# A change to a kernel

A Trainium2 kernel in Tile for eight cores. Each change is traced through the code before it is run; then its result is given, and at the end why.

## The inputs

From the reference program:

~~~python
D_MODEL = 1024
BATCH = 1
SEQ = 1024
DEPTH = 1
N_HEADS = 8
HEAD_DIM = 64
N_KV_HEADS = 2
GROUP = N_HEADS // N_KV_HEADS
ATTN_WIDTH = N_HEADS * HEAD_DIM
KV_WIDTH = 2 * N_KV_HEADS * HEAD_DIM
N_NSA_BRANCHES = 3
CMP_BLOCK = 32
CMP_STRIDE = 16
CMP_HIDDEN = 64
SEL_BLOCK = 64
SEL_TOP_N = 16
WINDOW = 512
Q_BLOCK = 128
POOL_GROUPS = 4
POOL_GROUP_DIM = 128
POOL_WIDTH = POOL_GROUPS * POOL_GROUP_DIM
POOL_WINDOWS = (2, 4, 8, 16)
N_MIXERS = 2
D_FF = 4 * D_MODEL
IN_WIDTH = ATTN_WIDTH + N_NSA_BRANCHES * KV_WIDTH + N_NSA_BRANCHES * N_HEADS + POOL_WIDTH + N_MIXERS * D_MODEL
EPS = 1e-6
NEG = -1e30
FORCE = 1e6
kernel_name = "nsa_pool_gated_hybrid"
_drawn_inputs = setup_float32
def setup_float32(seed: int = 0) -> dict:
    key = jax.random.key(0)
    ks = jax.random.split(key, 16)
    def nrm(k, shape, fan_in):
        return jax.random.normal(k, shape, jnp.float32) * (fan_in ** -0.5)
    def gain(k, shape):
        return 1.0 + 0.02 * jax.random.normal(k, shape, jnp.float32)
    return {
        "x": jax.random.normal(ks[0], (BATCH, SEQ, D_MODEL), jnp.float32),
        "norm1_g": gain(ks[1], (DEPTH, D_MODEL)),
        "w_in": nrm(ks[2], (DEPTH, D_MODEL, IN_WIDTH), D_MODEL),
        "cmp_pe": 0.02 * jax.random.normal(ks[3], (DEPTH, 2, CMP_BLOCK, HEAD_DIM), jnp.float32),
        "cmp_w1": nrm(ks[4], (DEPTH, 2, CMP_BLOCK, HEAD_DIM, CMP_HIDDEN), CMP_BLOCK * HEAD_DIM),
        "cmp_w2": nrm(ks[5], (DEPTH, 2, CMP_HIDDEN, HEAD_DIM), CMP_HIDDEN),
        "w_attn_proj": nrm(ks[6], (DEPTH, ATTN_WIDTH, D_MODEL), ATTN_WIDTH),
        "w_pool": nrm(ks[7], (DEPTH, POOL_GROUPS, POOL_GROUP_DIM, POOL_GROUP_DIM), POOL_GROUP_DIM),
        "pool_scale": gain(ks[8], (DEPTH, POOL_WIDTH)),
        "w_pool_proj": nrm(ks[9], (DEPTH, POOL_WIDTH, D_MODEL), POOL_WIDTH),
        "w_out": nrm(ks[10], (DEPTH, D_MODEL, D_MODEL), D_MODEL),
        "norm2_g": gain(ks[11], (DEPTH, D_MODEL)),
        "w_ff1": nrm(ks[12], (DEPTH, D_MODEL, D_FF), D_MODEL),
        "w_ff2": nrm(ks[13], (DEPTH, D_FF, D_MODEL), D_FF),
        "final_g": gain(ks[14], (D_MODEL,)),
    }
def setup_float32(seed=0):
    import zlib
    import numpy as np
    out = dict(_drawn_inputs(seed))
    spreads = {}
    factors = {'norm1_g': 4.742,
     'cmp_pe': 200.0,
     'pool_scale': 18.338,
     'norm2_g': 13.312,
     'final_g': 23.653}
    for name, (base, spread) in spreads.items():
        noise = np.random.default_rng([zlib.crc32(name.encode()), seed]).standard_normal(out[name].shape)
        drawn = base * np.exp(spread * noise) if base else spread * noise
        out[name] = __import__('jax').numpy.asarray(drawn.astype(out[name].dtype))
    for name, factor in factors.items():
        out[name] = (out[name] * factor).astype(out[name].dtype)
    return out
def setup_inputs():
    return {k: jnp.asarray(v).astype(jnp.bfloat16) for k, v in setup_float32(0).items()}
~~~

## The kernel

This version passes the check below. Parts that the changes do not touch are left out, as marked.

~~~python
from concourse import mybir
import concourse.bass as bass
from concourse.kernels.custom_comms.operand import DstId, remote_transfer
from concourse.libnrt import (
    TRN2_NUM_CORES_PER_NODE as NODE,
    PhysicalAddress,
    get_dma_mask_from_physical,
    logical_to_physical_core_id,
)
BF = mybir.dt.bfloat16
F32 = mybir.dt.float32
ALU = mybir.AluOpType
ACT = mybir.ActivationFunctionType
AX = mybir.AxisListType
ALL = [list(range(8))]
NEGM = -1e30
def input_shard_spec():
    return {"x": (None, ("core_a", "core_b", "hbm"), None)}
def kernel(tc, ins, outs):
    nc = tc.nc
    x_d = ins["x"][0]
    w_in_d = ins["w_in"][0].rearrange("(ko p) c -> p ko c", p=128)
    out_d = outs[0][0]
    from contextlib import ExitStack
    with ExitStack() as es:
        sb = es.enter_context(tc.sbuf_pool(name="sb", bufs=1))
        wp = es.enter_context(tc.sbuf_pool(name="wp", bufs=5))
        pb = es.enter_context(tc.psum_pool(name="pb", bufs=2))
        pm = es.enter_context(tc.psum_pool(name="pm", bufs=2))
        po = es.enter_context(tc.psum_pool(name="po", bufs=1))
        pf = es.enter_context(tc.psum_pool(name="pf", bufs=1))
        e1s = es.enter_context(ExitStack())
        e1 = e1s.enter_context(tc.sbuf_pool(name="e1", bufs=1))
        def big():
            return pb.tile([128, 1024], F32, name="big")
        def mm1(dt=F32):
            if dt == BF:
                return pm.tile([128, 1024], BF, name="mm1")
            return pm.tile([128, 512], F32, name="mm1")
        def one(pool, name, dt=F32):
            return pool.tile([128, 1024 if dt == BF else 512], dt, name=name)
        chain = []
        gate = []
        def sync_dep(inst, on, why):
            tc.add_manual_dep(inst.ins, on.ins.name,
                              mybir.DependencyInfo(mybir.DependencyClass.Sync, mybir.DependencyReason.DATA),
                              reason=why)
        def load(out, in_, depth=2):
            i = nc.sync.dma_start(out=out, in_=in_)
            if len(chain) >= depth:
                sync_dep(i, chain[-depth], "load pacing")
            if gate:
                sync_dep(i, gate.pop(), "exchange first")
            chain.append(i)
            return i
        pid = nc.gpsimd.partition_id()
        prev = nc.gpsimd.snap((pid + 7) % 8)
        nz = nc.gpsimd.snap((pid + 7) // 8)
        zeros = sb.tile([128, 512], BF, name="zeros")
        nc.vector.memset(zeros[:], 0.0)
        warm = sb.tile([128, 1], F32, name="warm")
        nc.scalar.activation(warm[:], zeros[:, 0:1], ACT.Tanh)
        x_sb = sb.tile([128, 1024], BF, name="x_sb")
        nc.sync.dma_start(out=x_sb[:], in_=x_d)
        gv = e1.tile([20, 128], BF, name="gv")
        nc.sync.dma_start(out=gv[0:8, :], in_=ins["norm1_g"][0].rearrange("(a b) -> a b", b=128))
        wa = e1.tile([128, 8, 1304], BF, name="wa")
# ... lines 68 to 71 left out
        pe_sb = e1.tile([32, 2, 64], BF, name="pe_sb")
        nc.sync.dma_start(out=pe_sb[:], in_=ins["cmp_pe"][0].rearrange("b l d -> l b d"))
        wpi = sb.tile([128, 8, 512], BF, name="wpi")
        load(wpi[:, 0:4, :], w_in_d[:, 0:4, 1304:1816], depth=3)
        w1 = sb.tile([128, 32, 64], BF, name="w1")
        w2 = sb.tile([128, 64], BF, name="w2")
        wt_ps = mm1()
        for _ in range(14):
            nc.tensor.matmul(wt_ps[:], lhsT=zeros[:, 0:128], rhs=zeros[:], start=True, stop=True)
        ident = sb.tile([128, 128], BF, name="ident")
        ones = sb.tile([128, 128], BF, name="ones")
        mhalf = sb.tile([128, 1], F32, name="mhalf")
        nc.gpsimd.memset(mhalf[:], -0.5)
        nc.gpsimd.memset(ones[:], 1.0)
        nc.gpsimd.affine_select(out=ident[:], in_=ones[:], pattern=[[-1, 128]], compare_op=ALU.is_equal,
                                fill=0.0, base=0, channel_multiplier=1)
        gT = sb.tile([128, 20], F32, name="gT")
# ... lines 89 to 91 left out
        def rms_rstd(src, name, pool):
            sq = pool.tile([128, 1024], BF, name="sq_junk")
            ss = pool.tile([128, 2], F32, name=f"ss_{name}")
            nc.scalar.activation(sq[:, 0:512], src[:, 0:512], ACT.Square, scale=1.0 / 32, accum_out=ss[:, 0:1])
            nc.vector.scalar_tensor_tensor(sq[:, 512:1024], src[:, 512:1024], 1.0 / 1024, src[:, 512:1024],
                                           op0=ALU.mult, op1=ALU.mult, accum_out=ss[:, 1:2])
            r = pool.tile([128, 1], F32, name=f"rs_{name}")
            nc.vector.tensor_scalar(r[:], ss[:, 0:1], ss[:, 1:2], 1e-6, op0=ALU.add, op1=ALU.add)
            nc.gpsimd.tensor_tensor(r[:], r[:], mhalf[:], op=ALU.pow)
            return r
        def norm_T(src, gcol, name, pool, hpool):
            r = rms_rstd(src, name, pool)
            xs = pool.tile([128, 1024], BF, name=f"xs_{name}")
            nc.vector.tensor_scalar(xs[:], src, r[:], None, op0=ALU.mult)
            hT = hpool.tile([128, 8, 128], BF, name=f"hT_{name}")
            ta = mm1(BF)[:, 0:640].rearrange("p (a b) -> p a b", a=5)
            tb = mm1(BF)[:, 0:384].rearrange("p (a b) -> p a b", a=3)
            for k in range(8):
                nc.tensor.transpose(ta[:, k, :] if k < 5 else tb[:, k - 5, :], xs[:, k * 128:(k + 1) * 128], ident[:])
            nc.vector.tensor_tensor(hT[:, 0:5, :], ta, gT[:, gcol:gcol + 5].unsqueeze(2).to_broadcast([128, 5, 128]),
                                    op=ALU.mult)
            for k in range(5, 8):
                nc.scalar.activation(hT[:, k, :], tb[:, k - 5, :], ACT.Copy, scale=gT[:, gcol + k:gcol + k + 1])
            return hT
        hT = norm_T(x_sb[:], 0, "n1", e1, sb)
        Tsend = e1.tile([64, 8, 3, 128], BF, name="Tsend")
        Csend = e1.tile([128, 8, 128], BF, name="Csend")
        Nsend = e1.tile([128, 8, 136], BF, name="Nsend")
        nc.gpsimd.memset(Nsend[:], 1.0)
        for s in range(8):
            nc.gpsimd.memset(Nsend[:, s, 133:134], 2.0 ** -(s + 1))
        def proj_T(t, n, cols):
            for k in range(8):
                nc.tensor.matmul(t[:, n * 128:(n + 1) * 128], lhsT=cols(k), rhs=hT[:, k, :],
                                 start=(k == 0), stop=(k == 7))
            return t[:, n * 128:(n + 1) * 128]
        def put(g, out, in_):
            return (nc.scalar.copy if g else nc.vector.tensor_copy)(out, in_)
        def cols(c):
            return lambda k: wa[:, k, c:c + 128]
        Cc = e1.tile([128, 2, 128], BF, name="Cc")
# ... lines 133 to 138 left out
        Kc = e1.tile([64, 2, 2, 128], BF, name="Kc")
# ... lines 140 to 158 left out
        gth = e1.tile([128, 24], F32, name="gth")
# ... lines 160 to 171 left out
        C = sb.tile([128, 8, 128], BF, name="C")
        N = sb.tile([128, 8, 136], BF, name="N")
        QK = sb.tile([128, 8, 3, 128], BF, name="QK")
        with tc.collective(replica_groups=ALL, shared_outs=[QK[0:64], C[:], N[:]], sems=3) as cc:
            pat = "R p S f -> S p R f"
            cc.remote_dma_broadcast_einops(C[:], Csend[:], remote_sem=cc.sems[0], rearrange=pat)
# ... lines 178 to 181 left out
            cc.wait_inc(cc.sems[0], 16, acquire=[C[:]])
            cc.wait_inc(cc.sems[2], 16, acquire=[QK[0:64]])
            cc.wait_inc(cc.sems[1], 16, acquire=[N[:]])
        gate.append(lastT)
        load(wpi[:, 4:8, :], w_in_d[:, 4:8, 1304:1816])
        gate.append(lastN)
        for b in range(2):
            load(w1[b * 64:(b + 1) * 64, :, :], ins["cmp_w1"][0, b].rearrange("l d h -> d l h"))
        load(w2[:], ins["cmp_w2"][0].rearrange("b h e -> (b h) e"))
        tri = sb.tile([128, 128], BF, name="tri")
        nc.gpsimd.affine_select(out=tri[:], in_=zeros[:, 0:128], pattern=[[-1, 128]], compare_op=ALU.is_ge,
                                fill=NEGM, base=0, channel_multiplier=1)
        edg = sb.tile([128, 128], BF, name="edg")
        nc.gpsimd.affine_select(out=edg[:], in_=zeros[:, 0:128], pattern=[[1, 128]], compare_op=ALU.is_gt,
                                fill=NEGM, base=0, channel_multiplier=-1)
        dsel = sb.tile([128, 8], BF, name="dsel")
        nc.gpsimd.memset(dsel[:], 0.0)
        for b in range(2):
            nc.gpsimd.affine_select(out=dsel[96:112, :], in_=dsel[96:112, :], pattern=[[-1, 8]],
                                    compare_op=ALU.not_equal, fill=1.0, base=-8 * b, channel_multiplier=1)
        statq = sb.tile([128, 8, 128], BF, name="statq")
        KC = sb.tile([128, 64], BF, name="KC")
        ii = e1.tile([128, 8, 2], F32, name="ii")
        nc.gpsimd.iota(ii[:, :, 0], pattern=[[128, 8]], base=0, channel_multiplier=0,
                       allow_small_or_imprecise_dtypes=True)
        nc.gpsimd.iota(ii[:, :, 1], pattern=[[0, 8]], base=0, channel_multiplier=1,
                       allow_small_or_imprecise_dtypes=True)
        aug = e1.tile([128, 3, 8, 64], BF, name="aug")
        nc.gpsimd.memset(aug[:], 0.0)
        nc.gpsimd.memset(QK[64:128, :, 0, :], 0.0)
        nc.gpsimd.memset(aug[:, 0, :, 0:2], 1.0)
        nc.vector.tensor_scalar(aug[:, 0, :, 2:4], ii[:], -1.0, None, op0=ALU.mult)
        for k in (1, 2):
            nc.vector.tensor_copy(aug[:, k, :, 0:2], ii[:])
            nc.gpsimd.memset(aug[:, k, :, 2:4], 1.0)
            nc.gpsimd.memset(aug[:, k, :, 32 + 8 * (k - 1):40 + 8 * (k - 1)], 1.0)
        for k in range(3):
            t = mm1(BF)
            tv = t[:].rearrange("p (a b) -> p a b", a=8)
            for j in range(8):
                nc.tensor.transpose(tv[64:128, j, :], aug[:, k, j, :], ident[:])
            put(k == 2, statq[64:128, :, :] if k == 0 else QK[64:128, :, k, :], tv[64:128])
        ci = e1.tile([1, 2, 64], F32, name="ci")
        nc.gpsimd.iota(ci[:, 0, :], pattern=[[128, 8], [0, 8]], base=0, channel_multiplier=0,
                       allow_small_or_imprecise_dtypes=True)
        nc.gpsimd.iota(ci[:, 1, :], pattern=[[0, 8], [16, 8]], base=31, channel_multiplier=0,
                       allow_small_or_imprecise_dtypes=True)
        cib = e1.tile([1, 2, 64], BF, name="cib")
        nc.vector.tensor_copy(cib[:], ci[:])
        caug = e1.tile([64, 64], BF, name="caug")
        nc.gpsimd.memset(caug[:], 0.0)
        nc.gpsimd.memset(caug[:, 2:4], 1.0)
        cmask = sb.tile([64, 1024], BF, name="cmask")
        zc = e1.tile([64, 1024], BF, name="zc")
        nc.gpsimd.memset(zc[:], 0.0)
        nc.gpsimd.affine_select(out=cmask[:], in_=zc[:], pattern=[[1, 1024]], compare_op=ALU.is_ge,
                                fill=NEGM, base=-31, channel_multiplier=-16)
        t = one(pf, "fill", BF)
        nc.tensor.transpose(t[:, 0:20], gv[:], ident[0:20, 0:20])
        nc.vector.tensor_copy(gT[:, 8:20], t[:, 8:20])
        peT = sb.tile([128, 32], BF, name="peT")
        t = one(pf, "fill", BF)
        nc.tensor.transpose(t[:, 0:32], pe_sb[:].rearrange("l b d -> l (b d)"), ident[0:32, 0:32])
        nc.vector.tensor_copy(peT[:], t[:, 0:32])
        t = one(po, "ops")
        for l in range(32):
            for b in range(2):
                p = slice(b * 64, b * 64 + 64)
                nc.tensor.matmul(t[p, 64:65], lhsT=w1[p, l, :], rhs=peT[p, l:l + 1], start=(l == 0), stop=(l == 31))
        peb = sb.tile([128, 1], F32, name="peb")
        nc.vector.tensor_copy(peb[:], t[:, 64:65])
        t = one(po, "ops")
# ... lines 254 to 257 left out
        nc.tensor.transpose(t[64:128, 0:64], caug[:], ident[0:64, 0:64])
        nc.vector.tensor_copy(KC[64:128, :], t[64:128, 0:64])
        u = sb.tile([128, 512], BF, name="u")
        t = one(pf, "fill")
        for k in range(8):
            nc.tensor.matmul(t[:], lhsT=hT[:, k, :], rhs=wpi[:, k, :], start=(k == 0), stop=(k == 7))
        u_done = nc.vector.tensor_copy(u[:], t[:])
        uall = sb.tile([128, 8, 512], BF, name="uall")
# ... lines 266 to 268 left out
        WIN = (2, 4, 8, 16)
        rec = sb.tile([128, 16], BF, name="rec")
        for c in range(16):
            i = nc.gpsimd.memset(rec[:, c:c + 1], 1.0 / (c + 1))
            if c == 0:
                sync_dep(i, u_done, "halo first")
        bm = sb.tile([128, 4, 2, 128], BF, name="bm")
        bh2 = sb.tile([128, 4, 2, 128], BF, name="bh2")
        sync_dep(nc.gpsimd.memset(bh2[96:128], 0.0), u_done, "halo first")
        for g, w in enumerate(WIN):
            sync_dep(nc.gpsimd.memset(bm[:, g, :, :], 1.0 / w), u_done, "halo first")
            nc.gpsimd.tensor_copy(bm[:, g, 0, 0:w], rec[:, 0:w])
            for v in range(2):
                nc.gpsimd.affine_select(out=bm[:, g, v, :], in_=bm[:, g, v, :], pattern=[[1, 128]],
# ... lines 283 to 289 left out
        bms = sb.tile([128, 4, 128], BF, name="bms")
        bhs = sb.tile([128, 4, 128], BF, name="bhs")
        uh = sb.tile([128, 512], BF, name="uh")
        nc.gpsimd.tensor_copy(bms[:], bm[:, :, bass.ds(nz, 1), :])
        nc.gpsimd.tensor_copy(bhs[96:128], bh2[96:128, :, bass.ds(nz, 1), :])
        nc.gpsimd.tensor_copy(uh[96:128, :], uall[96:128, bass.ds(prev, 1), :])
        wpl = sb.tile([128, 4, 128], BF, name="wpl")
        load(wpl[:], ins["w_pool"][0].rearrange("g c d -> c g d"))
        wmg = []
        for m in range(2):
            w = wp.tile([128, 8, 1024], BF, name="wbig")
            for q in range(4):
                c = 1816 + m * 1024 + q * 256
                load(w[:, :, q * 256:(q + 1) * 256], w_in_d[:, :, c:c + 256])
            wmg.append(w)
        wpp = sb.tile([128, 4, 1024], BF, name="wpp")
        load(wpp[:], ins["w_pool_proj"][0].rearrange("(g c) d -> c g d", c=128))
        wap = sb.tile([128, 4, 1024], BF, name="wap")
        load(wap[:], ins["w_attn_proj"][0].rearrange("(g c) d -> c g d", c=128))
        def load_big(src_fn, name="wbig"):
            w = wp.tile([128, 8, 1024], BF, name=name)
            for q in range(4):
                load(w[:, q * 2:(q + 1) * 2, :], src_fn(q))
            return w
# ... lines 314 to 317 left out
        fg = sb.tile([128, 1024], BF, name="fg")
        load(fg[:], ins["final_g"][:].unsqueeze(0).to_broadcast([128, 1024]))
        wf2 = [wp.tile([128, 8, 1024], BF, name="wbig") for _ in range(4)]
# ... lines 321 to 326 left out
        e2s = es.enter_context(ExitStack())
        e2 = e2s.enter_context(tc.sbuf_pool(name="e2", bufs=1, reuse_waits="tile"))
        Cf = C[:].rearrange("p r t -> p (r t)")
        VC = sb.tile([128, 65], BF, name="VC")
        nc.gpsimd.memset(VC[:, 64:65], 1.0)
        hg = e2.tile([128, 64], BF, name="hg")
        nc.gpsimd.memset(hg[:], 0.0)
        def compress_mm():
            t = one(po, "ops")
            for l in range(32):
                for b in range(2):
                    p = slice(b * 64, b * 64 + 64)
                    nc.tensor.matmul(t[p, 0:63], lhsT=w1[p, l, :], rhs=Cf[p, l:l + 993:16], start=(l == 0),
                                     stop=(l == 31))
            hx = e2.tile([128, 64], F32, name="hx")
            nc.scalar.activation(hx[:, 0:63], t[:, 0:63], ACT.Identity, bias=peb[:])
            h2_ = e2.tile([128, 64], F32, name="h2_")
            nc.vector.tensor_tensor(h2_[:, 0:63], hx[:, 0:63], hx[:, 0:63], op=ALU.mult)
            nc.vector.tensor_scalar(h2_[:, 0:63], h2_[:, 0:63], 0.044715, 1.0, op0=ALU.mult, op1=ALU.add)
            nc.vector.tensor_tensor(h2_[:, 0:63], h2_[:, 0:63], hx[:, 0:63], op=ALU.mult)
            nc.scalar.activation(h2_[:, 0:63], h2_[:, 0:63], ACT.Tanh, scale=0.7978845608028654)
            nc.vector.scalar_tensor_tensor(hg[:, 0:63], h2_[:, 0:63], 1.0, hx[:, 0:63], op0=ALU.add, op1=ALU.mult)
        def compress_out():
            t = one(po, "ops")
            nc.tensor.matmul(t[0:64, 0:64], lhsT=w2[0:64, :], rhs=hg[0:64, :], start=True, stop=True)
            nc.vector.tensor_scalar(KC[0:64, :], t[0:64, 0:64], 0.5, None, op0=ALU.mult)
            t = one(po, "ops")
            for z in range(2):
                nc.tensor.matmul(t[z * 64:z * 64 + 64, 0:64], lhsT=hg[64:128, :], rhs=w2[64:128, :], start=True,
                                 stop=True)
            nc.vector.tensor_scalar(VC[:, 0:64], t[:, 0:64], 0.5, None, op0=ALU.mult)
        slope = sb.tile([128, 1], F32, name="slope")
        nc.vector.tensor_copy(slope[64:68, :], N[64:68, 0, 133:134])
        nc.vector.tensor_scalar(QK[64:68, :, 0, :], statq[64:68], slope[64:68, :], None, op0=ALU.mult)
        KR = 128
        mx = [sb.tile([128, 2, 8], F32, name=f"mx{i}") for i in range(4)]
        for i in range(4):
            nc.gpsimd.memset(mx[i][:], 0.0)
        o_all = sb.tile([128, 8, 64], BF, name="o_all")
        ocw = e2.tile([128, 8, 64], F32, name="ocw")
        def cmp_attn():
            S = big()
            for i in range(8):
                sl = S[:, i * 64:(i + 1) * 64]
                nc.tensor.matmul(sl, lhsT=QK[0:68, i, 0, :], rhs=KC[0:68, :], start=True, stop=False)
                nc.tensor.matmul(sl, lhsT=cmask[:, i * 128:(i + 1) * 128], rhs=ident[0:64, 0:64], start=False,
                                 stop=True)
            Sv = S[:, 0:512].rearrange("p (a b) -> p a b", a=8)
            mc = e2.tile([128, 8], F32, name="mc")
            nc.vector.tensor_reduce(mc[:], Sv, axis=AX.X, op=ALU.max)
            nc.vector.tensor_scalar(mc[:], mc[:], -1e20, None, op0=ALU.max)
            sc = e2.tile([128, 8, 64], F32, name="sc")
            nc.vector.tensor_tensor(sc[:], Sv, mc[:].unsqueeze(2).to_broadcast([128, 8, 64]), op=ALU.subtract)
            Pc = e2.tile([128, 512], BF, name="Pc")
            nc.scalar.activation(Pc[:], sc[:].rearrange("p a b -> p (a b)"), ACT.Exp)
            t = one(po, "ops", BF)
            for a in range(4):
                nc.tensor.transpose(t[:, a * 128:(a + 1) * 128], Pc[:, a * 128:(a + 1) * 128], ident[:])
            PcT = e2.tile([128, 4, 128], BF, name="PcT")
            nc.vector.tensor_copy(PcT[:].rearrange("p a b -> p (a b)"), t[:, 0:512])
            ob = [big()[:, 0:512].rearrange("p (a b) -> p a b", a=4) for _ in range(2)]
            for i in range(8):
                z = i % 2
                nc.tensor.matmul(ob[z][:, i // 2, 0:65], lhsT=PcT[z * 64:z * 64 + 64, i // 2, :],
                                 rhs=VC[z * 64:z * 64 + 64, :], start=True, stop=True)
            rc = e2.tile([128, 8], F32, name="rc")
            for z in range(2):
                nc.vector.tensor_scalar(rc[:, z::2], ob[z][:, :, 64], 1e-30, None, op0=ALU.max)
            nc.vector.reciprocal(rc[:], rc[:])
            nc.vector.tensor_tensor(rc[:], rc[:], N[:, :, 130], op=ALU.mult)
            for z in range(2):
                nc.vector.tensor_tensor(ocw[:, z::2, :], ob[z][:, :, 0:64],
                                        rc[:, z::2].unsqueeze(2).to_broadcast([128, 4, 64]), op=ALU.mult)
        def max_pass(hf):
            for jj in range(2):
                i = hf * 2 + jj
                for br in range(2):
                    k0 = 0 if br == 0 else max(0, i - 4)
                    S = big()
                    n = i + 1 - k0
                    for c0 in range(0, n, 4):
                        cn = min(4, n - c0)
                        last = c0 + cn == n
                        edge = br == 1 and c0 == 0 and i >= 4
                        nc.tensor.matmul(S[:, c0 * 128:(c0 + cn) * 128], lhsT=QK[0:KR, i, 0, :],
                                         rhs=QK[0:KR, k0 + c0:k0 + c0 + cn, 1 + br, :], start=True,
                                         stop=not (last or edge))
                        if last:
                            nc.tensor.matmul(S[:, (n - 1) * 128:n * 128], lhsT=ident[:], rhs=tri[:], start=False,
                                             stop=not edge)
                        if edge:
                            nc.tensor.matmul(S[:, 0:128], lhsT=ident[:], rhs=edg[:], start=False, stop=True)
                    nc.vector.tensor_reduce(mx[hf][:, br, i:i + 1], S[:, 0:n * 128], axis=AX.X, op=ALU.max)
            nm = sb.tile([128, 16], BF, name=f"nm{hf}")
            nc.vector.tensor_scalar(nm[:], mx[hf][:].rearrange("p a b -> p (a b)"), -1e20, -1.0, op0=ALU.max,
                                    op1=ALU.mult)
            t = one(po, "ops", BF)
            nc.tensor.transpose(t[96:112, 0:128], nm[:], ident[:], tile_position=(0, 96))
            nc.vector.tensor_tensor(
                QK[96:112, hf * 2:hf * 2 + 2, 0, :],
                t[96:112, 0:128].unsqueeze(1).to_broadcast([16, 2, 128]),
                dsel[96:112, hf * 2:hf * 2 + 2].unsqueeze(2).to_broadcast([16, 2, 128]), op=ALU.mult)
        wsum = []
        def exp_pass(hf):
            q_lo = hf * 2
            got = []
            for br in range(2):
# ... lines 434 to 447 left out
                P = e2.tile([128, len(banks) * 512], BF, name=f"P{hf}{br}")
                where = {}
                for b0, bk in enumerate(banks):
                    S = mm1()
# ... lines 452 to 469 left out
                got.append(where)
# ... lines 471 to 480 left out
            rl = e2.tile([128, 2, 2], F32, name=f"rl{hf}")
            nc.vector.reciprocal(rl[:], ov[:, :, :, 64])
            nc.vector.tensor_tensor(rl[:], rl[:], N[:, q_lo:q_lo + 2, 131:133], op=ALU.mult)
            wt = e2.tile([128, 2, 2, 64], F32, name=f"wt{hf}")
# ... lines 485 to 489 left out
            return pv
        def flush(eng=nc.gpsimd):
            while wsum:
                q_lo, wt = wsum.pop(0)
                eng.tensor_tensor(o_all[:, q_lo:q_lo + 2, :], wt[:, :, 0, :], ocw[:, q_lo:q_lo + 2, :],
                                        op=ALU.add)
        th = sb.tile([128, 2, 8, 128], BF, name="th")
        def merge_gate(m, c4, after=None):
            t = one(pf, "fill")
            for c in range(4):
                for k in range(8):
                    i = nc.tensor.matmul(t[:, c * 128:(c + 1) * 128],
                                         lhsT=wmg[m][:, k, (c4 * 4 + c) * 128:(c4 * 4 + c + 1) * 128],
                                         rhs=hT[:, k, :], start=(k == 0), stop=(k == 7))
                    if after is not None and c == 0 and k == 0:
                        tc.add_manual_dep(i.ins, after.ins.name, mybir.DependencyInfo(
                            mybir.DependencyClass.NoSync, mybir.DependencyReason.DATA), reason="fill the exchange")
            nc.scalar.activation(th[:, m, c4 * 4:c4 * 4 + 4, :].rearrange("p a b -> p (a b)"), t[:], ACT.Tanh,
                                 scale=0.5)
        bb = sb.tile([128, 8, 128], BF, name="bb")
        def pool_mid():
            t = one(pf, "fill")
            for g in range(4):
                nc.tensor.matmul(t[:, g * 128:(g + 1) * 128], lhsT=u[:, g * 128:(g + 1) * 128], rhs=bms[:, g, :],
                                 start=True, stop=False)
                nc.tensor.matmul(t[:, g * 128:(g + 1) * 128], lhsT=uh[96:128, g * 128:(g + 1) * 128], rhs=bhs[96:128, g, :],
                                 start=False, stop=True, tile_position=(96, 0))
            pT = sb.tile([128, 4, 128], BF, name="pT")
            nc.vector.tensor_copy(pT[:].rearrange("p a b -> p (a b)"), t[:])
            t = one(pf, "fill")
            for g in range(4):
                nc.tensor.matmul(t[:, g * 128:(g + 1) * 128], lhsT=wpl[:, g, :], rhs=pT[:, g, :], start=True, stop=True)
            yp = sb.tile([128, 4, 128], BF, name="yp")
            nc.vector.tensor_tensor(yp[:], t[:].rearrange("p (a b) -> p a b", a=4),
                                    gT[:, 16:20].unsqueeze(2).to_broadcast([128, 4, 128]), op=ALU.mult)
            return yp
        def pool_out(yp):
            for q in range(2):
                t = one(pf, "fill")
                for c in range(4):
                    for g in range(4):
                        nc.tensor.matmul(t[:, c * 128:(c + 1) * 128], lhsT=wpp[:, g, (q * 4 + c) * 128:(q * 4 + c + 1) * 128],
                                         rhs=yp[:, g, :], start=(g == 0), stop=(g == 3))
                nc.vector.scalar_tensor_tensor(bb[:, q * 4:q * 4 + 4, :], th[:, 1, q * 4:q * 4 + 4, :], 1.0,
                                               t[:].rearrange("p (a b) -> p a b", a=4), op0=ALU.add, op1=ALU.mult)
        compress_mm()
        max_pass(0)
        max_pass(1)
        compress_out()
        exp_pass(0)
        merge_gate(1, 0)
        max_pass(2)
        cmp_attn()
        exp_pass(1)
        merge_gate(1, 1)
        max_pass(3)
        flush()
        yp = pool_mid()
        exp_pass(2)
        flush()
        pool_out(yp)
        merge_gate(0, 0)
        last_pv = exp_pass(3)
        flush(nc.vector)
        merge_gate(0, 1, after=last_pv)
        om = sb.tile([128, 8, 64], BF, name="om")
# ... lines 556 to 558 left out
        e2s.close()
        lt = es.enter_context(tc.sbuf_pool(name="lt", bufs=1, reuse_waits="tile"))
        oT = lt.tile([128, 4, 128], BF, name="oT")
        t = mm1(BF)
# ... lines 563 to 567 left out
        two = sb.tile([128, 128], BF, name="two")
        nc.gpsimd.tensor_scalar(two[:], ident[:], 2.0, None, op0=ALU.mult)
        yT = lt.tile([128, 8, 128], BF, name="yT")
        for q in range(2):
# ... lines 572 to 577 left out
            ya = lt.tile([128, 4, 128], BF, name=f"ya{q}")
# ... lines 579 to 588 left out
        x2 = lt.tile([128, 1024], F32, name="x2")
        x2b = lt.tile([128, 1024], BF, name="x2b")
# ... lines 591 to 595 left out
        h2T = lt.tile([128, 8, 128], BF, name="h2T")
        ta = mm1(BF)[:, 0:512].rearrange("p (a b) -> p a b", a=4)
        tb = [mm1(BF)[:, 0:256].rearrange("p (a b) -> p a b", a=2),
              pb.tile([128, 2048], BF, name="big")[:, 0:256].rearrange("p (a b) -> p a b", a=2)]
# ... lines 600 to 609 left out
        def sumsq(src, n, out, eng):
            sq = lt.tile([128, 512], BF, name="sqj")
            if eng is nc.scalar:
                nc.scalar.activation(sq[:, 0:n], src, ACT.Square, scale=1.0 / 32, accum_out=out)
            else:
                nc.vector.scalar_tensor_tensor(sq[:, 0:n], src, 1.0 / 1024, src, op0=ALU.mult, op1=ALU.mult,
                                               accum_out=out)
        ss2 = lt.tile([128, 2], F32, name="ss2")
        r2 = lt.tile([128, 1], F32, name="r2")
# ... lines 619 to 622 left out
        fT = lt.tile([128, 32, 128], BF, name="fT")
        for j4 in range(8):
# ... lines 625 to 632 left out
            fr = lt.tile([128, 512], BF, name=f"fr{j4 % 2}")
            nc.scalar.activation(fr[:], t[:], ACT.Relu)
            nc.vector.tensor_tensor(fT[:, j4 * 4:j4 * 4 + 4, :].rearrange("p a b -> p (a b)"), fr[:], fr[:], op=ALU.mult)
        x3 = lt.tile([128, 1024], F32, name="x3")
        xg = lt.tile([128, 1024], F32, name="xg")
        of = lt.tile([128, 1024], BF, name="of")
        ss3 = lt.tile([128, 4], F32, name="ss3")
        r3 = lt.tile([128, 2], F32, name="r3")
# ... lines 641 to 662 left out
        ev = wp.tile([128, 2, 8, 512], BF, name="wbig")
# ... lines 664 to 689 left out
~~~

## The check

Each version is built for the chip and then run in the instruction-level simulator with its race detector on. The run must end, and the outputs must be finite and agree with the reference within bounds. A version can fail by a data race, a semaphore race, a deadlock, NaN or inf, wrong values, a read of memory that it has not written, or a refusal by the build. The simulator fills memory that was never written with NaN and refuses most reads of bytes that still belong to an earlier tile. Tile gives a tile its slot at its first write; tiles of one tag take their slots in the order in which the code first writes them, while other ready work may be reordered; a deadlock over slots is found when the kernel is built.

## Change 1, to the kernel above

~~~diff
--- before.py
+++ after.py
@@ -53,9 +53,8 @@
                 sync_dep(i, gate.pop(), "exchange first")
             chain.append(i)
             return i
-        pid = nc.gpsimd.partition_id()
-        prev = nc.gpsimd.snap((pid + 7) % 8)
-        nz = nc.gpsimd.snap((pid + 7) // 8)
+        pool_order = ExitStack()
+        pool_order.enter_context(tc.manual_schedule(engines={mybir.EngineType.Pool}))
         zeros = sb.tile([128, 512], BF, name="zeros")
         nc.vector.memset(zeros[:], 0.0)
         warm = sb.tile([128, 1], F32, name="warm")
@@ -72,9 +71,10 @@
         pe_sb = e1.tile([32, 2, 64], BF, name="pe_sb")
         nc.sync.dma_start(out=pe_sb[:], in_=ins["cmp_pe"][0].rearrange("b l d -> l b d"))
         wpi = sb.tile([128, 8, 512], BF, name="wpi")
-        load(wpi[:, 0:4, :], w_in_d[:, 0:4, 1304:1816], depth=3)
         w1 = sb.tile([128, 32, 64], BF, name="w1")
         w2 = sb.tile([128, 64], BF, name="w2")
+        w1v = ins["cmp_w1"][0].rearrange("b l d h -> b d l h")
+        load(w1[0:64, :, :], w1v[0], depth=3)
         wt_ps = mm1()
         for _ in range(14):
             nc.tensor.matmul(wt_ps[:], lhsT=zeros[:, 0:128], rhs=zeros[:], start=True, stop=True)
@@ -113,13 +113,40 @@
             for k in range(5, 8):
                 nc.scalar.activation(hT[:, k, :], tb[:, k - 5, :], ACT.Copy, scale=gT[:, gcol + k:gcol + k + 1])
             return hT
-        hT = norm_T(x_sb[:], 0, "n1", e1, sb)
-        Tsend = e1.tile([64, 8, 3, 128], BF, name="Tsend")
-        Csend = e1.tile([128, 8, 128], BF, name="Csend")
         Nsend = e1.tile([128, 8, 136], BF, name="Nsend")
+        QK = sb.tile([128, 8, 3, 128], BF, name="QK")
+        KC = sb.tile([128, 64], BF, name="KC")
+        ii = e1.tile([128, 8, 2], F32, name="ii")
+        aug = e1.tile([128, 3, 8, 64], BF, name="aug")
+        ci = e1.tile([1, 2, 64], F32, name="ci")
+        caug = e1.tile([64, 64], BF, name="caug")
+        zc = e1.tile([64, 1024], BF, name="zc")
+        nc.vector.memset(aug[:], 0.0)
+        nc.vector.memset(QK[64:128, :, 0, :], 0.0)
+        nc.vector.memset(zc[:], 0.0)
+        nc.gpsimd.iota(ii[:, :, 0], pattern=[[128, 8]], base=0, channel_multiplier=0,
+                       allow_small_or_imprecise_dtypes=True)
+        nc.gpsimd.iota(ii[:, :, 1], pattern=[[0, 8]], base=0, channel_multiplier=1,
+                       allow_small_or_imprecise_dtypes=True)
         nc.gpsimd.memset(Nsend[:], 1.0)
         for s in range(8):
             nc.gpsimd.memset(Nsend[:, s, 133:134], 2.0 ** -(s + 1))
+        nc.gpsimd.memset(aug[:, 0, :, 0:2], 1.0)
+        for k in (1, 2):
+            nc.gpsimd.memset(aug[:, k, :, 2:4], 1.0)
+            nc.gpsimd.memset(aug[:, k, :, 32 + 8 * (k - 1):40 + 8 * (k - 1)], 1.0)
+        hT = norm_T(x_sb[:], 0, "n1", e1, sb)
+        nc.gpsimd.iota(ci[:, 0, :], pattern=[[128, 8], [0, 8]], base=0, channel_multiplier=0,
+                       allow_small_or_imprecise_dtypes=True)
+        nc.gpsimd.iota(ci[:, 1, :], pattern=[[0, 8], [16, 8]], base=31, channel_multiplier=0,
+                       allow_small_or_imprecise_dtypes=True)
+        nc.gpsimd.memset(caug[:], 0.0)
+        nc.gpsimd.memset(caug[:, 2:4], 1.0)
+        pid = nc.gpsimd.partition_id()
+        prev = nc.gpsimd.snap((pid + 7) % 8)
+        nz = nc.gpsimd.snap((pid + 7) // 8)
+        Tsend = e1.tile([64, 8, 3, 128], BF, name="Tsend")
+        Csend = e1.tile([128, 8, 128], BF, name="Csend")
         def proj_T(t, n, cols):
             for k in range(8):
                 nc.tensor.matmul(t[:, n * 128:(n + 1) * 128], lhsT=cols(k), rhs=hT[:, k, :],
@@ -171,7 +198,6 @@
                                         op0=ALU.mult, op1=ALU.add)
         C = sb.tile([128, 8, 128], BF, name="C")
         N = sb.tile([128, 8, 136], BF, name="N")
-        QK = sb.tile([128, 8, 3, 128], BF, name="QK")
         with tc.collective(replica_groups=ALL, shared_outs=[QK[0:64], C[:], N[:]], sems=3) as cc:
             pat = "R p S f -> S p R f"
             cc.remote_dma_broadcast_einops(C[:], Csend[:], remote_sem=cc.sems[0], rearrange=pat)
@@ -182,12 +208,11 @@
             cc.wait_inc(cc.sems[0], 16, acquire=[C[:]])
             cc.wait_inc(cc.sems[2], 16, acquire=[QK[0:64]])
             cc.wait_inc(cc.sems[1], 16, acquire=[N[:]])
-        gate.append(lastT)
-        load(wpi[:, 4:8, :], w_in_d[:, 4:8, 1304:1816])
         gate.append(lastN)
-        for b in range(2):
-            load(w1[b * 64:(b + 1) * 64, :, :], ins["cmp_w1"][0, b].rearrange("l d h -> d l h"))
+        load(w1[64:128, :, :], w1v[1])
         load(w2[:], ins["cmp_w2"][0].rearrange("b h e -> (b h) e"))
+        for q in range(2):
+            load(wpi[:, q * 4:q * 4 + 4, :], w_in_d[:, q * 4:q * 4 + 4, 1304:1816])
         tri = sb.tile([128, 128], BF, name="tri")
         nc.gpsimd.affine_select(out=tri[:], in_=zeros[:, 0:128], pattern=[[-1, 128]], compare_op=ALU.is_ge,
                                 fill=NEGM, base=0, channel_multiplier=1)
@@ -199,43 +224,28 @@
         for b in range(2):
             nc.gpsimd.affine_select(out=dsel[96:112, :], in_=dsel[96:112, :], pattern=[[-1, 8]],
                                     compare_op=ALU.not_equal, fill=1.0, base=-8 * b, channel_multiplier=1)
+        cmask = sb.tile([64, 1024], BF, name="cmask")
+        nc.gpsimd.affine_select(out=cmask[:], in_=zc[:], pattern=[[1, 1024]], compare_op=ALU.is_ge,
+                                fill=NEGM, base=-31, channel_multiplier=-16)
+        VC = sb.tile([128, 65], BF, name="VC")
+        nc.gpsimd.memset(VC[:, 64:65], 1.0)
+        mx = [sb.tile([128, 2, 8], F32, name=f"mx{i}") for i in range(4)]
+        for i in range(4):
+            nc.gpsimd.memset(mx[i][:], 0.0)
+        two = sb.tile([128, 128], BF, name="two")
+        nc.gpsimd.tensor_scalar(two[:], ident[:], 2.0, None, op0=ALU.mult)
         statq = sb.tile([128, 8, 128], BF, name="statq")
-        KC = sb.tile([128, 64], BF, name="KC")
-        ii = e1.tile([128, 8, 2], F32, name="ii")
-        nc.gpsimd.iota(ii[:, :, 0], pattern=[[128, 8]], base=0, channel_multiplier=0,
-                       allow_small_or_imprecise_dtypes=True)
-        nc.gpsimd.iota(ii[:, :, 1], pattern=[[0, 8]], base=0, channel_multiplier=1,
-                       allow_small_or_imprecise_dtypes=True)
-        aug = e1.tile([128, 3, 8, 64], BF, name="aug")
-        nc.gpsimd.memset(aug[:], 0.0)
-        nc.gpsimd.memset(QK[64:128, :, 0, :], 0.0)
-        nc.gpsimd.memset(aug[:, 0, :, 0:2], 1.0)
         nc.vector.tensor_scalar(aug[:, 0, :, 2:4], ii[:], -1.0, None, op0=ALU.mult)
         for k in (1, 2):
             nc.vector.tensor_copy(aug[:, k, :, 0:2], ii[:])
-            nc.gpsimd.memset(aug[:, k, :, 2:4], 1.0)
-            nc.gpsimd.memset(aug[:, k, :, 32 + 8 * (k - 1):40 + 8 * (k - 1)], 1.0)
         for k in range(3):
             t = mm1(BF)
             tv = t[:].rearrange("p (a b) -> p a b", a=8)
             for j in range(8):
                 nc.tensor.transpose(tv[64:128, j, :], aug[:, k, j, :], ident[:])
             put(k == 2, statq[64:128, :, :] if k == 0 else QK[64:128, :, k, :], tv[64:128])
-        ci = e1.tile([1, 2, 64], F32, name="ci")
-        nc.gpsimd.iota(ci[:, 0, :], pattern=[[128, 8], [0, 8]], base=0, channel_multiplier=0,
-                       allow_small_or_imprecise_dtypes=True)
-        nc.gpsimd.iota(ci[:, 1, :], pattern=[[0, 8], [16, 8]], base=31, channel_multiplier=0,
-                       allow_small_or_imprecise_dtypes=True)
         cib = e1.tile([1, 2, 64], BF, name="cib")
         nc.vector.tensor_copy(cib[:], ci[:])
-        caug = e1.tile([64, 64], BF, name="caug")
-        nc.gpsimd.memset(caug[:], 0.0)
-        nc.gpsimd.memset(caug[:, 2:4], 1.0)
-        cmask = sb.tile([64, 1024], BF, name="cmask")
-        zc = e1.tile([64, 1024], BF, name="zc")
-        nc.gpsimd.memset(zc[:], 0.0)
-        nc.gpsimd.affine_select(out=cmask[:], in_=zc[:], pattern=[[1, 1024]], compare_op=ALU.is_ge,
-                                fill=NEGM, base=-31, channel_multiplier=-16)
         t = one(pf, "fill", BF)
         nc.tensor.transpose(t[:, 0:20], gv[:], ident[0:20, 0:20])
         nc.vector.tensor_copy(gT[:, 8:20], t[:, 8:20])
@@ -244,24 +254,24 @@
         nc.tensor.transpose(t[:, 0:32], pe_sb[:].rearrange("l b d -> l (b d)"), ident[0:32, 0:32])
         nc.vector.tensor_copy(peT[:], t[:, 0:32])
         t = one(po, "ops")
-        for l in range(32):
-            for b in range(2):
-                p = slice(b * 64, b * 64 + 64)
-                nc.tensor.matmul(t[p, 64:65], lhsT=w1[p, l, :], rhs=peT[p, l:l + 1], start=(l == 0), stop=(l == 31))
-        peb = sb.tile([128, 1], F32, name="peb")
-        nc.vector.tensor_copy(peb[:], t[:, 64:65])
-        t = one(po, "ops")
         for k in range(2):
             nc.tensor.matmul(t[0:64, k:k + 1], lhsT=cib[0:1, k, :], rhs=ones[0:1, 0:1], start=True, stop=True)
         nc.vector.tensor_copy(caug[:, 0:2], t[0:64, 0:2])
         t = one(po, "ops", BF)
         nc.tensor.transpose(t[64:128, 0:64], caug[:], ident[0:64, 0:64])
         nc.vector.tensor_copy(KC[64:128, :], t[64:128, 0:64])
+        t = big()
+        for b in range(2):
+            p = slice(b * 64, b * 64 + 64)
+            for l in range(32):
+                nc.tensor.matmul(t[p, 64:65], lhsT=w1[p, l, :], rhs=peT[p, l:l + 1], start=(l == 0), stop=(l == 31))
+        peb = sb.tile([128, 1], F32, name="peb")
+        nc.vector.tensor_copy(peb[:], t[:, 64:65])
         u = sb.tile([128, 512], BF, name="u")
         t = one(pf, "fill")
         for k in range(8):
             nc.tensor.matmul(t[:], lhsT=hT[:, k, :], rhs=wpi[:, k, :], start=(k == 0), stop=(k == 7))
-        u_done = nc.vector.tensor_copy(u[:], t[:])
+        nc.vector.tensor_copy(u[:], t[:])
         uall = sb.tile([128, 8, 512], BF, name="uall")
         with tc.collective(replica_groups=ALL, shared_outs=[uall[96:128]], sems=1) as cc:
             cc.remote_dma_broadcast_einops(uall[96:128], u[96:128], remote_sem=cc.sems[0], repeat="R p f -> S p R f")
@@ -269,14 +279,12 @@
         WIN = (2, 4, 8, 16)
         rec = sb.tile([128, 16], BF, name="rec")
         for c in range(16):
-            i = nc.gpsimd.memset(rec[:, c:c + 1], 1.0 / (c + 1))
-            if c == 0:
-                sync_dep(i, u_done, "halo first")
+            nc.gpsimd.memset(rec[:, c:c + 1], 1.0 / (c + 1))
         bm = sb.tile([128, 4, 2, 128], BF, name="bm")
         bh2 = sb.tile([128, 4, 2, 128], BF, name="bh2")
-        sync_dep(nc.gpsimd.memset(bh2[96:128], 0.0), u_done, "halo first")
+        nc.gpsimd.memset(bh2[96:128], 0.0)
         for g, w in enumerate(WIN):
-            sync_dep(nc.gpsimd.memset(bm[:, g, :, :], 1.0 / w), u_done, "halo first")
+            nc.gpsimd.memset(bm[:, g, :, :], 1.0 / w)
             nc.gpsimd.tensor_copy(bm[:, g, 0, 0:w], rec[:, 0:w])
             for v in range(2):
                 nc.gpsimd.affine_select(out=bm[:, g, v, :], in_=bm[:, g, v, :], pattern=[[1, 128]],
@@ -293,15 +301,17 @@
         nc.gpsimd.tensor_copy(bms[:], bm[:, :, bass.ds(nz, 1), :])
         nc.gpsimd.tensor_copy(bhs[96:128], bh2[96:128, :, bass.ds(nz, 1), :])
         nc.gpsimd.tensor_copy(uh[96:128, :], uall[96:128, bass.ds(prev, 1), :])
+        pool_order.close()
         wpl = sb.tile([128, 4, 128], BF, name="wpl")
-        load(wpl[:], ins["w_pool"][0].rearrange("g c d -> c g d"))
+        wpl_load = lambda: load(wpl[:], ins["w_pool"][0].rearrange("g c d -> c g d"))
         wmg = []
-        for m in range(2):
+        for m in (1, 0):
             w = wp.tile([128, 8, 1024], BF, name="wbig")
             for q in range(4):
                 c = 1816 + m * 1024 + q * 256
                 load(w[:, :, q * 256:(q + 1) * 256], w_in_d[:, :, c:c + 256])
             wmg.append(w)
+        wpl_load()
         wpp = sb.tile([128, 4, 1024], BF, name="wpp")
         load(wpp[:], ins["w_pool_proj"][0].rearrange("(g c) d -> c g d", c=128))
         wap = sb.tile([128, 4, 1024], BF, name="wap")
@@ -327,10 +337,8 @@
         e2s = es.enter_context(ExitStack())
         e2 = e2s.enter_context(tc.sbuf_pool(name="e2", bufs=1, reuse_waits="tile"))
         Cf = C[:].rearrange("p r t -> p (r t)")
-        VC = sb.tile([128, 65], BF, name="VC")
-        nc.gpsimd.memset(VC[:, 64:65], 1.0)
         hg = e2.tile([128, 64], BF, name="hg")
-        nc.gpsimd.memset(hg[:], 0.0)
+        nc.vector.memset(hg[:, 63:64], 0.0)
         def compress_mm():
             t = one(po, "ops")
             for l in range(32):
@@ -359,9 +367,6 @@
         nc.vector.tensor_copy(slope[64:68, :], N[64:68, 0, 133:134])
         nc.vector.tensor_scalar(QK[64:68, :, 0, :], statq[64:68], slope[64:68, :], None, op0=ALU.mult)
         KR = 128
-        mx = [sb.tile([128, 2, 8], F32, name=f"mx{i}") for i in range(4)]
-        for i in range(4):
-            nc.gpsimd.memset(mx[i][:], 0.0)
         o_all = sb.tile([128, 8, 64], BF, name="o_all")
         ocw = e2.tile([128, 8, 64], F32, name="ocw")
         def cmp_attn():
@@ -417,16 +422,19 @@
                         if edge:
                             nc.tensor.matmul(S[:, 0:128], lhsT=ident[:], rhs=edg[:], start=False, stop=True)
                     nc.vector.tensor_reduce(mx[hf][:, br, i:i + 1], S[:, 0:n * 128], axis=AX.X, op=ALU.max)
+                    yield
             nm = sb.tile([128, 16], BF, name=f"nm{hf}")
             nc.vector.tensor_scalar(nm[:], mx[hf][:].rearrange("p a b -> p (a b)"), -1e20, -1.0, op0=ALU.max,
                                     op1=ALU.mult)
-            t = one(po, "ops", BF)
+            t = mm1(BF)
             nc.tensor.transpose(t[96:112, 0:128], nm[:], ident[:], tile_position=(0, 96))
             nc.vector.tensor_tensor(
                 QK[96:112, hf * 2:hf * 2 + 2, 0, :],
                 t[96:112, 0:128].unsqueeze(1).to_broadcast([16, 2, 128]),
                 dsel[96:112, hf * 2:hf * 2 + 2].unsqueeze(2).to_broadcast([16, 2, 128]), op=ALU.mult)
+            yield
         wsum = []
+        last_pv = [None]
         def exp_pass(hf):
             q_lo = hf * 2
             got = []
@@ -467,6 +475,7 @@
                             where[(kt, i)] = P[:, o:o + 128]
                         off += n
                     nc.scalar.activation(P[:, b0 * 512:b0 * 512 + off], S[:, 0:off], ACT.Exp)
+                    yield
                 got.append(where)
             ops = one(po, "ops")
             ov = ops[:, 0:260].rearrange("p (a b c) -> p a b c", a=2, b=2)
@@ -478,6 +487,7 @@
                         pv = nc.tensor.matmul(ov[:, z, br, :], lhsT=got[br][(kt, i)],
                                               rhs=N[:, kt, br * 65:br * 65 + 65], start=(n_ == 0),
                                               stop=(n_ == len(kts) - 1))
+                    yield
             rl = e2.tile([128, 2, 2], F32, name=f"rl{hf}")
             nc.vector.reciprocal(rl[:], ov[:, :, :, 64])
             nc.vector.tensor_tensor(rl[:], rl[:], N[:, q_lo:q_lo + 2, 131:133], op=ALU.mult)
@@ -487,71 +497,80 @@
             eng = nc.vector if hf == 3 else nc.gpsimd
             eng.tensor_tensor(wt[:, :, 0, :], wt[:, :, 0, :], wt[:, :, 1, :], op=ALU.add)
             wsum.append((q_lo, wt))
-            return pv
+            last_pv[0] = pv
         def flush(eng=nc.gpsimd):
             while wsum:
                 q_lo, wt = wsum.pop(0)
                 eng.tensor_tensor(o_all[:, q_lo:q_lo + 2, :], wt[:, :, 0, :], ocw[:, q_lo:q_lo + 2, :],
                                         op=ALU.add)
         th = sb.tile([128, 2, 8, 128], BF, name="th")
-        def merge_gate(m, c4, after=None):
+        def merge_gate(m, c4):
             t = one(pf, "fill")
             for c in range(4):
                 for k in range(8):
-                    i = nc.tensor.matmul(t[:, c * 128:(c + 1) * 128],
-                                         lhsT=wmg[m][:, k, (c4 * 4 + c) * 128:(c4 * 4 + c + 1) * 128],
-                                         rhs=hT[:, k, :], start=(k == 0), stop=(k == 7))
-                    if after is not None and c == 0 and k == 0:
-                        tc.add_manual_dep(i.ins, after.ins.name, mybir.DependencyInfo(
-                            mybir.DependencyClass.NoSync, mybir.DependencyReason.DATA), reason="fill the exchange")
+                    nc.tensor.matmul(t[:, c * 128:(c + 1) * 128],
+                                     lhsT=wmg[1 - m][:, k, (c4 * 4 + c) * 128:(c4 * 4 + c + 1) * 128],
+                                     rhs=hT[:, k, :], start=(k == 0), stop=(k == 7))
+                yield
             nc.scalar.activation(th[:, m, c4 * 4:c4 * 4 + 4, :].rearrange("p a b -> p (a b)"), t[:], ACT.Tanh,
                                  scale=0.5)
         bb = sb.tile([128, 8, 128], BF, name="bb")
-        def pool_mid():
+        def pool_branch():
             t = one(pf, "fill")
             for g in range(4):
                 nc.tensor.matmul(t[:, g * 128:(g + 1) * 128], lhsT=u[:, g * 128:(g + 1) * 128], rhs=bms[:, g, :],
                                  start=True, stop=False)
                 nc.tensor.matmul(t[:, g * 128:(g + 1) * 128], lhsT=uh[96:128, g * 128:(g + 1) * 128], rhs=bhs[96:128, g, :],
                                  start=False, stop=True, tile_position=(96, 0))
+            yield
             pT = sb.tile([128, 4, 128], BF, name="pT")
             nc.vector.tensor_copy(pT[:].rearrange("p a b -> p (a b)"), t[:])
             t = one(pf, "fill")
             for g in range(4):
                 nc.tensor.matmul(t[:, g * 128:(g + 1) * 128], lhsT=wpl[:, g, :], rhs=pT[:, g, :], start=True, stop=True)
+            yield
             yp = sb.tile([128, 4, 128], BF, name="yp")
             nc.vector.tensor_tensor(yp[:], t[:].rearrange("p (a b) -> p a b", a=4),
                                     gT[:, 16:20].unsqueeze(2).to_broadcast([128, 4, 128]), op=ALU.mult)
-            return yp
-        def pool_out(yp):
             for q in range(2):
                 t = one(pf, "fill")
                 for c in range(4):
                     for g in range(4):
                         nc.tensor.matmul(t[:, c * 128:(c + 1) * 128], lhsT=wpp[:, g, (q * 4 + c) * 128:(q * 4 + c + 1) * 128],
                                          rhs=yp[:, g, :], start=(g == 0), stop=(g == 3))
+                yield
                 nc.vector.scalar_tensor_tensor(bb[:, q * 4:q * 4 + 4, :], th[:, 1, q * 4:q * 4 + 4, :], 1.0,
                                                t[:].rearrange("p (a b) -> p a b", a=4), op0=ALU.add, op1=ALU.mult)
-        compress_mm()
-        max_pass(0)
-        max_pass(1)
-        compress_out()
-        exp_pass(0)
-        merge_gate(1, 0)
-        max_pass(2)
-        cmp_attn()
-        exp_pass(1)
-        merge_gate(1, 1)
-        max_pass(3)
-        flush()
-        yp = pool_mid()
-        exp_pass(2)
-        flush()
-        pool_out(yp)
-        merge_gate(0, 0)
-        last_pv = exp_pass(3)
-        flush(nc.vector)
-        merge_gate(0, 1, after=last_pv)
+        def run(*streams):
+            streams = [iter(x) for x in streams]
+            while streams:
+                for x in list(streams):
+                    if next(x, run) is run:
+                        streams.remove(x)
+        def some(x, n):
+            for _ in range(n):
+                if next(x, run) is run:
+                    return
+                yield
+        def fillers():
+            yield from merge_gate(1, 0)
+            yield from merge_gate(1, 1)
+            yield from pool_branch()
+            yield from merge_gate(0, 0)
+            yield from merge_gate(0, 1)
+        with tc.manual_schedule(engines={mybir.EngineType.PE}):
+            fill = fillers()
+            compress_mm()
+            run(max_pass(0))
+            run(max_pass(1), exp_pass(0))
+            compress_out()
+            run(max_pass(2), exp_pass(1), some(fill, 2))
+            cmp_attn()
+            run(max_pass(3), exp_pass(2), some(fill, 6))
+            flush()
+            run(exp_pass(3), some(fill, 6))
+            flush(nc.vector)
+            run(fill)
         om = sb.tile([128, 8, 64], BF, name="om")
         with tc.collective(replica_groups=ALL, shared_outs=[om[:]], sems=1) as cc:
             cc.remote_dma_broadcast_einops(om[:], o_all[:], remote_sem=cc.sems[0], rearrange="R p S f -> S p R f")
@@ -565,8 +584,6 @@
         for g in range(4):
             nc.tensor.transpose(tv[:, g, :], omf[:, g * 128:(g + 1) * 128], ident[:])
         nc.vector.tensor_copy(oT[:], tv)
-        two = sb.tile([128, 128], BF, name="two")
-        nc.gpsimd.tensor_scalar(two[:], ident[:], 2.0, None, op0=ALU.mult)
         yT = lt.tile([128, 8, 128], BF, name="yT")
         for q in range(2):
             t = mm1()
~~~

### Trace

1. Hunks in order.
- Pool instructions are put under `tc.manual_schedule`. The `pid`, `prev` and `nz` lines move down.
- The first half of `wpi` leaves the early load and `w1[0:64]` takes its place through `w1v`.
- `Nsend`, `QK`, `KC`, `ii`, `aug`, `ci`, `caug`, `zc` and their constants move ahead of `norm_T`. Three zero fills move from Pool to DVE.
- `QK` is declared before the first collective. The `lastT` gate goes; `w1[64:128]`, `w2` and two `wpi` pieces follow `lastN`.
- `cmask`, `VC`, `mx` and `two` move up. The `peb` sum moves from tag `ops` to `big`, with `b` outermost.
- The `u_done` edges go. `wmg` loads in order (1, 0); `wpl` loads after it.
- `hg` is zeroed only in column 63, on DVE.
- `max_pass`, `exp_pass`, `merge_gate` and the pool branch become generators. The `nm` transpose moves from `ops` to `mm1`. PE is put in code order for the attention part.

2. Can Pool in code order deadlock? The printed sequence is `mhalf`, `ones`, `ident`, two iotas, `Nsend`, the `aug` constants, the `pow` of `rms_rstd`, `ci`, `caug`, the ids, the first collective, the masks, `VC`, `mx`, `two`, the `u` exchange, the band matrices, and the copies from `bm`, `bh2` and `uall`. The `aug` writes wait for `nc.vector.memset(aug[:], 0.0)`, which reads nothing. `pow` waits for `ss`, which needs `x_sb` and nothing later on Pool. The second exchange waits for `u`, made on PE from `hT` and `wpi`. `wpi` follows loads gated by `lastN`, which is bound before that load (its line is left out). Every printed edge points backwards in the code, so no printed cycle exists. Each core queues its first sends in the code before its `wait_inc` lines.

3. Does any moved constant lose its order? In `aug`, the whole-tile zero comes first; then columns 0:2 of k=0 get 1, and for k=1 columns 2:4 and 32:40, for k=2 columns 2:4 and 40:48. Later DVE writes 2:4 of k=0 and 0:2 of k=1,2 from `ii`. Every cross-engine overlap is on a named tile, which Tile tracks. `caug` is zeroed whole, then 2:4 set, then 0:2 copied in from PSUM; its transpose comes afterwards. `zc` is written before `cmask` reads it, and `ident` exists before `two`.

4. Does the early `QK` memset collide with remote writes? It covers partitions 64:128, slot 0. The collective shares `QK[0:64]`, so the bytes are disjoint. Slots 1 and 2 of 64:128 still come from `put`; rows 64:68 of slot 0 are rewritten with `slope` after the memset. Rows 96:112 stay zero until that half's `max_pass` writes them. `sb` has one buffer and a unique name, so no other tile owns the bytes.

5. Loads. `w1v[0]` is d, l, h with shape 64×32×64, matching `w1[0:64, :, :]`; `w1v[1]` fills 64:128. The `wpi` loop gives q=0 slices 0:4 and q=1 slices 4:8, all before the `u` matmuls read k=0..7. One gate is appended and the next load pops it. `wmg[0]` now holds m=1; `wmg[1 - m]` gives index 0 for m=1 and index 1 for m=0, which is right. Of the two, m=1 is used first, so its `wbig` slot frees first. `wpl`, `wpp` and `wap` precede the later large loads, so pacing cannot place them behind a slot that awaits the merge gates. Remaining large loads are left out in part.

6. `peb` in `big`. For b=0, l=0..31 accumulates in partitions 0:64, column 64; then b=1 uses 64:128. The Trainium skill says a start clears bits per bank and written quadrant, so the second start leaves quadrants 0 and 1 alone. The copy reads exactly column 64 on all partitions. Space: `big` already has its two slots, and the four pools take 4+2+1+1 = 8 banks as before.

7. `hg`: DVE sets column 63, and `scalar_tensor_tensor` writes 0:63. `compress_out` reads columns 0:64, so every byte has a writer. `VC` column 64 and all `mx` tiles are written by Pool before `cmp_attn` and `max_pass`.

8. Does PE in code order wait on a slot held by a suspended generator? Tags by stream: `max_pass` uses `big` and now `mm1`; `exp_pass` uses `mm1`, then `ops`; the fillers use only `fill`.
- `max_pass` reduces each `big` before its yield, and its `mm1` is read by `tensor_tensor` before its yield.
- `exp_pass` issues the `Exp` that reads `S` before its yield. Its `ops` tile does stay open across yields, but a partner needing `ops` would be required for a cycle, and the `nm` transpose has left that tag.
- `compress_out` and `cmp_attn` use `ops` only between calls of `run`, when each `exp_pass` has run to its end.
The left-out lines of `exp_pass` are not judged. No printed slot cycle remains.

9. Filler trips. Yields number 4+4 for m=1, 4 in `pool_branch`, and 4+4 for m=0: 20. `some` takes 2, 6 and 6, and `run(fill)` finishes the other 6. After two, the `fill` tile is half written while `cmp_attn` runs, but nobody else asks for that tag. After eight, the second Tanh has not been emitted; the next `next` emits it before the pool branch asks for its tile. Each column group runs k=0..7 without a yield inside, so no start falls inside an open sum of that bank. In `pool_branch` both matmuls of each g precede the yield. `th[:, 1]` is complete before `bb` reads it.

10. Data order of the halves. `max_pass(0)` finishes before `exp_pass(0)` begins; `max_pass(1)` ends in the second `run`, before `exp_pass(1)`; 2 ends before `exp_pass(2)`, and 3 before `exp_pass(3)`. While 1 writes `QK[96:112, 2:4, 0]`, pass 0 needs queries 0:2. `mx[hf]` is one tile per half. At the end of `run`, `next(x, run) is run` removes each stream, so no last segment is skipped.

11. Does `flush` find `ocw`? The first call follows `cmp_attn` and `run(max_pass(3), exp_pass(2), ...)`. It pops q_lo 0, 2 and 4; the last call pops 6 on DVE. `o_all` is then complete before the `om` exchange. Dropping `after=last_pv` removes only an order edge with no data behind it.

12. Removed `u_done` edges: they delayed constant fills of `rec`, `bh2` and `bm`, which do not read `u`. `bms`, `bhs` and `uh` still read tiles with tracked writers; `prev` and `nz` are computed above them on Pool.

13. Weighing: no fault follows from the printed lines. The riskiest new access is the `nm` transpose interleaved with an open `ops` tile, closed by `t = mm1(BF)`, whose reader is emitted before the yield. Residual risk lies in the left-out collective and `exp_pass` lines under the fixed orders. The forecast is a pass.

Verdict before the run: it passes the check (chance of passing: 83 in 100).

### Result

The version passed the check.

## Why change 1 passed

A near version deadlocked:

~~~text
concourse.bass_interp.DeadlockException: Deadlock detected!
Tile ops_790 (needed by I-791, InstMatmult from kernel.py::430) is waiting for a slot of tag 'ops' (without tag= or offset=, a tile's tag is its name) of pool 'po' (bufs=1); all of that tag's slots are held by ops_781.
Tile wbig_614 (needed by I-615, InstDMACopy from kernel.py::49) is waiting for a slot of tag 'wbig' (without tag= or offset=, a tile's tag is its name) of pool 'wp' (bufs=5); all of that tag's slots are held by wbig_584, wbig_589, wbig_599, wbig_604, wbig_609.
If the tiles on a line above must be live at the same time, raise bufs= for their tag or give some of them another tag.
[cut]
~~~

From that version to this one:

~~~diff
--- before.py
+++ after.py
@@ -427,5 +427,5 @@
             nc.vector.tensor_scalar(nm[:], mx[hf][:].rearrange("p a b -> p (a b)"), -1e20, -1.0, op0=ALU.max,
                                     op1=ALU.mult)
-            t = one(po, "ops", BF)
+            t = mm1(BF)
             nc.tensor.transpose(t[96:112, 0:128], nm[:], ident[:], tile_position=(0, 96))
             nc.vector.tensor_tensor(
~~~

The easiest place to break is the pairing of `max_pass` with `exp_pass` in `run` under `manual_schedule` on PE. `exp_pass` opens the single `ops` slot and then yields between its `pv` matmuls. Its readers, beginning with `nc.vector.reciprocal(rl[:], ov[:, :, :, 64])`, come only after the last of them. A partner that asks for `ops` meanwhile puts its PE instruction ahead of those matmuls.

The near version did this with `t = one(po, "ops", BF)`. The message says `ops_790`, needed by `InstMatmult`, waits while `ops_781` holds the only slot. The hunk puts line 430, which the message names, at the `nm` transpose, and the only printed `ops` tile that `run` leaves open at a yield is the `ov` tile. `max_pass(1)` reaches its transpose on its fifth turn. PE order keeps the rest of `pv` behind the transpose. The `wbig` line is likely a consequence: with PE stopped, no weight slot frees.

`t = mm1(BF)` breaks the cycle. `pm` has two slots, and each printed `mm1` tile in these streams has its last reader emitted before a yield: `Exp` for `S`, `tensor_tensor` for `t`. The deciding rule comes from the code (PE fixed in code order, `bufs=1`), and the message confirms it. The kernel before the change also used `ops` there, but each pass ran to its end before the next began.

The trace in hindsight. The forecast was right. Step 8 decided it: the `ops` tile stays open across yields, and the `nm` transpose "has left that tag"; the near version shows the cycle that would otherwise close. Recounted: five yields in `max_pass`; fillers 4+4+4+4+4 = 20, taken as 2, 6, 6 and 6; PSUM 4+2+1+1 = 8 banks. Step 1 has one slip: the tiles `ci` and `caug` are declared ahead of `norm_T`, but their constants are filled after it, as step 2 lists them. Nothing later rests on that slip. Steps 2, 5 and 8 rested partly on left-out collective, load and `exp_pass` lines. The passing run settles those doubts for the build and the simulator; on a chip it is not run.

To carry over. When passes become interleaved generators and PE is fixed in code order, list for each single-slot PSUM tag the tiles still unread at a yield, and check that no partner stream asks for that tag before their last reader is emitted.
